# A change to a kernel

A Trainium2 kernel in Tile for eight cores. Each change is traced through the code before it is run; then its result is given, and at the end why.

## The inputs

From the reference program:

~~~python
D_MODEL = 1024
BATCH = 1
SEQ = 1024
DEPTH = 2
HEAD_DIM = 64
N_HEADS_GDN = D_MODEL // 2 // HEAD_DIM
N_HEADS_RWKV = D_MODEL // 2 // HEAD_DIM
W_GDN = N_HEADS_GDN * HEAD_DIM
W_RWKV = N_HEADS_RWKV * HEAD_DIM
CONV_WIDTH = 4
GDN_CHUNK = 64
RWKV_DECAY_LORA = 64
RWKV_ICLR_LORA = 64
RWKV_GATE_LORA = 128
RWKV_GN_EPS = 64e-5
RWKV_IN = 3 * W_RWKV + RWKV_DECAY_LORA + RWKV_ICLR_LORA + RWKV_GATE_LORA
AB_IN = 4 * W_GDN + 2 * N_HEADS_GDN + RWKV_IN
AB_SPLITS = [3 * W_GDN, 4 * W_GDN, 4 * W_GDN + N_HEADS_GDN, 4 * W_GDN + 2 * N_HEADS_GDN]
RWKV_SPLITS = [W_RWKV, 2 * W_RWKV, 3 * W_RWKV, 3 * W_RWKV + RWKV_DECAY_LORA,
               3 * W_RWKV + RWKV_DECAY_LORA + RWKV_ICLR_LORA]
N_HEADS_RET = 8
RET_KEY_DIM = D_MODEL // N_HEADS_RET
RET_VAL_DIM = 2 * RET_KEY_DIM
W_RET_V = N_HEADS_RET * RET_VAL_DIM
RET_IN = 2 * D_MODEL + 2 * W_RET_V
RET_SPLITS = [D_MODEL, 2 * D_MODEL, 2 * D_MODEL + W_RET_V]
RET_CHUNK = 128
RET_GN_EPS = 1e-6
D_FF = 4 * D_MODEL
~~~

The reference program's inputs, by name, type and shape, before any split over the cores:

~~~text
x: bfloat16 [1, 1024, 1024]
norm_mix_pre: bfloat16 [2, 1024]
norm_mix_post: bfloat16 [2, 1024]
norm_mlp_pre: bfloat16 [2, 1024]
norm_mlp_post: bfloat16 [2, 1024]
mlp_w_up: bfloat16 [2, 1024, 4096]
mlp_w_down: bfloat16 [2, 4096, 1024]
ab_w_in: bfloat16 [1, 1024, 3856]
gdn_conv_w: bfloat16 [1, 4, 1536]
gdn_a_log: bfloat16 [1, 8]
gdn_dt_bias: bfloat16 [1, 8]
gdn_norm_w: bfloat16 [1, 64]
rwkv_mu: bfloat16 [1, 1792]
rwkv_w0: bfloat16 [1, 512]
rwkv_w2: bfloat16 [1, 64, 512]
rwkv_a0: bfloat16 [1, 512]
rwkv_a2: bfloat16 [1, 64, 512]
rwkv_g2: bfloat16 [1, 128, 512]
rwkv_k_k: bfloat16 [1, 512]
rwkv_k_a: bfloat16 [1, 512]
rwkv_r_k: bfloat16 [1, 8, 64]
rwkv_ln_w: bfloat16 [1, 512]
rwkv_ln_b: bfloat16 [1, 512]
ab_w_out: bfloat16 [1, 1024, 1024]
ret_w_in: bfloat16 [1, 1024, 6144]
ret_gn_w: bfloat16 [1, 2048]
ret_w_out: bfloat16 [1, 2048, 1024]
~~~

## The kernel

This version passes the check below. Parts that the changes do not touch are left out, as marked.

~~~python
import numpy as np
import ml_dtypes
from concourse import mybir
import concourse.bass as bass
from concourse.kernels.custom_comms import mesh
F32 = mybir.dt.float32
BF = mybir.dt.bfloat16
A = mybir.AluOpType
AF = mybir.ActivationFunctionType
# ... lines 10 to 16 stand in the diff
        "gdn_a_log": (None, c8),
        "gdn_dt_bias": (None, c8),
        "rwkv_k_k": (None, c8),
        "rwkv_k_a": (None, c8),
        "rwkv_r_k": (None, c8, None),
        "rwkv_ln_w": (None, c8),
        "rwkv_ln_b": (None, c8),
        "ret_gn_w": (None, c8),
# ... lines 25 to 47 stand in the diff
    perm = np.zeros((128, 128))
    for j in range(64):
        perm[2 * j + 1, 2 * j] = -1.0
        perm[2 * j, 2 * j + 1] = 1.0
    bits["perm"] = perm
    bits["caus"] = (i[:, None] <= i[None, :])
    off, o, arrs = {}, 0, []
    for k, v in bits.items():
        v = np.asarray(v, np.float32)
        off[k] = (o, o + v.shape[1])
        o += v.shape[1]
        arrs.append(v)
    cb = np.concatenate(arrs, 1).astype(ml_dtypes.bfloat16)
# ... lines 61 to 69 stand in the diff
        bsel[p, p, 0] = 1.0
        bsel[p, 8 + p, 1] = 1.0
        if p:
            prev[p, p - 1, 0] = 1.0
    ang = (1.0 / (10000.0 ** np.linspace(0.0, 1.0, 64))).astype(np.float32)
    th = (np.arange(1024, dtype=np.float32)[None, :] * ang[:, None]).astype(np.float64)
    cs = np.repeat(np.cos(th), 2, 0)
    sn = np.repeat(np.sin(th), 2, 0)
    rope = np.concatenate([cs, sn], 1)
    lg = np.log1p(-np.exp2(-5.0 - np.arange(8)))
    tt = np.arange(1024) + 1
    gam = np.concatenate([np.exp(lg[:, None] * tt), np.exp(-lg[:, None] * tt) * 128 ** -0.5], 1)
    bf = ml_dtypes.bfloat16
    return dict(id=ident.astype(bf), cb=cb, sel=sel.astype(bf), colc=colc, bsel=bsel.astype(bf), prev=prev.astype(bf),
                rope=rope.astype(bf), gam=gam.astype(bf)), off
def kernel(tc, ins, outs):
    nc = tc.nc
    V, S, G, PE = nc.vector, nc.scalar, nc.gpsimd, nc.tensor
# ... lines 88 to 93 left out
    TT, TS, STT, CP, MM = V.tensor_tensor, V.tensor_scalar, V.scalar_tensor_tensor, V.tensor_copy, PE.matmul
    GT = G.tensor_tensor
# ... lines 96 to 100 left out
    def ACT(out, in_, func, **kw):
        i = S.activation(out, in_, func, **kw)
        if func in (AF.Ln, AF.Exp, AF.Silu, AF.Tanh):
            if tab_now:
                tc.add_manual_dep(i.ins, tab_now[-1].ins.name, NOSYNC, reason="table set")
            tab_users.append(i)
        return i
    def table(name):
        p = S.preload_act_table_set(name)
# ... lines 110 to 115 left out
    with ExitStack() as es:
        CP_ = es.enter_context(tc.sbuf_pool(name="cst", bufs=1))
        RG = es.enter_context(tc.sbuf_pool(name="ring", bufs=6))
        PS = es.enter_context(tc.psum_pool(name="ps", bufs=4))
        def ps32(tag="pa"):
            return PS.tile([128, 512], F32, tag=tag, name="psf" + tag)
        def ps16(tag="pa"):
            return PS.tile([128, 1024], BF, tag=tag, name="psb" + tag)
        cb = CP_.tile([128, cn["cb"].shape[1]], BF, name="cb")
        identt = CP_.tile([128, 128], BF, name="identt")
        ident = identt[:]
        def C(k):
            return cb[:, off[k][0]:off[k][1]]
        mh = CP_.tile([128, 16], F32, name="mh")
        G.memset(mh[:], -0.5)
        eps6 = CP_.tile([128, 1], F32, name="eps6")
        eps64 = CP_.tile([128, 1], F32, name="eps64")
        G.memset(eps64[:], 64e-5)
        G.memset(eps6[:], 1e-6)
# ... lines 135 to 141 left out
        def ring(src, gate=None):
            t = RG.tile([128, 8, 1024], BF, tag="ring", name="rg")
            for h in range(2):
                d = DMA(out=t[:, h * 4:h * 4 + 4], in_=src[:, h * 4:h * 4 + 4, :])
                if gate is not None:
                    after(d, gate)
            return t
        def ring_up(layer, j, gate=None):
            return ring(ins["mlp_w_up"][layer].rearrange("(k p) f -> p k f", p=128)[:, :, j * 1024:(j + 1) * 1024], gate)
        def ring_down(layer, j, gate=None):
            return ring(ins["mlp_w_down"][layer, j * 1024:(j + 1) * 1024, :].rearrange("(i p) d -> p i d", p=128), gate)
        def rsq(P, ss, n, scale, eps):
            t = P.tile([128, n], F32, name="rsqa", bufs=2)
            TS(out=t[:], in0=ss, scalar1=scale, scalar2=eps, op0=A.mult, op1=A.add)
            r = P.tile([128, n], F32, name="rsqb", bufs=2)
            GT(out=r[:], in0=t[:], in1=mh[:, 0:n], op=A.pow)
            return r
        def rstd(P, ss, np_=128, n=1, scale=1.0 / 1024, eps=None, name="rst"):
            t = P.tile([128, n], F32, name=name + "a", bufs=2)
            ACT(t[0:np_], ss, AF.Ln, scale=scale, bias=(eps6 if eps is None else eps)[0:np_])
            o = P.tile([128, n], F32, name=name + "b", bufs=2)
# ... lines 163 to 169 left out
        def fl(t):
            return t.rearrange("p a b -> p (a b)")
# ... lines 172 to 194 left out
        def junction(P, f, wpost, hin, scl, wpre):
# ... lines 196 to 199 left out
            for i in range(2):
                sl = slice(i * 512, (i + 1) * 512)
# ... lines 202 to 211 left out
            for i in range(2):
                sl = slice(i * 512, (i + 1) * 512)
# ... lines 214 to 229 left out
        def mlp(P, uo, ups, downs):
            hT = P.tile([128, 32, 128], BF, name="hT")
            for b in range(8):
                w = ups[b // 2]
                p = ps32("pa")
# ... lines 235 to 238 left out
                rl = P.tile([128, 512], BF, name="rl", bufs=3)
                ACT(rl[:], p[:], AF.Relu)
                TT(out=hT[:, b * 4:(b + 1) * 4].rearrange("p a b -> p (a b)"), in0=rl[:], in1=rl[:], op=A.mult)
            f = [ps32("pb"), ps32("pb")]
# ... lines 243 to 246 left out
        with tc.sbuf_pool(name="m0", bufs=1) as P:
            esG = ExitStack()
            PG = esG.enter_context(tc.sbuf_pool(name="m0g", bufs=1))
            esA = ExitStack()
            PA = esA.enter_context(tc.sbuf_pool(name="m0a", bufs=1))
# ... lines 252 to 255 left out
            nc.scalar.dma_start(out=ident, in_=cd["id"][:, :])
# ... lines 257 to 261 left out
            win = [PA.tile([128, 8, MT_[T]], BF, name="win%d" % T) for T in range(4)]
            def wload(T, j, o):
                DMA(out=win[T][:, :, j * 64:(j + 1) * 64], in_=wr[:, :, bass.ds(pid * 64 + o, 64)])
# ... lines 265 to 282 left out
            G.memset(cw[:], 0.0)
            G.memset(cw[64:128, 1, 3:4], 1.0)
            G.memset(dg3[:], 0.0)
# ... lines 286 to 305 left out
            G.memset(w2p[64:128, 0, :], 0.0)
            G.memset(w2p[0:64, 1, :], 0.0)
            G.memset(wa0[:], 0.0)
# ... lines 309 to 313 left out
            DMA(out=cb[:], in_=cd["cb"][:, :])
            ab = P.tile([128, 2], BF, name="ab")
            DMA(out=ab[:, 0:1], in_=ins["gdn_a_log"][0].partition_broadcast(128))
            DMA(out=ab[:, 1:2], in_=ins["gdn_dt_bias"][0].partition_broadcast(128))
# ... lines 318 to 324 stand in the diff
                DMA(out=rows[:, i, :], in_=ins[nm][0].partition_broadcast(128))
            DMA(out=rows[:, 5, :], in_=ins["rwkv_r_k"][0, 0].partition_broadcast(128))
            DMA(out=xown[:], in_=xf[bass.ds(pid * 128, 128), :])
            for nm in ("norm_mix_post", "norm_mlp_post"):
                wn[nm, 0] = bcrow(CP_, ins[nm][0], 1024, "%s%d" % (nm, 0), nc.sync)
            def rb(i, n=8):
                return rows[:, i, :].unsqueeze(1).to_broadcast([128, n, 64])
            wcol = CP_.tile([128, 4, 8], BF, name="wcol")
            p = ps16("pb")
            PE.transpose(p[:, 0:32], nrow[:], ident[0:32, 0:32])
            CP(wcol[:].rearrange("p a b -> p (a b)"), p[:, 0:32])
            def wscale(w, m, l, tt):
                tt(out=w, in0=w, in1=wcol[:, l, :].unsqueeze(2).to_broadcast([128, 8, m]), op=A.mult)
            def norm_rows(x, np_, nm):
                sqd = PA.tile([128, 1024], BF, name="sqd")
                ss = PA.tile([128, 1], F32, name="xss", bufs=3)
                ACT(sqd[0:np_], x, AF.Square, accum_out=ss[0:np_])
                r = rstd(PA, ss[0:np_], np_)
                u = PA.tile([128, 1024], BF, name="xu", bufs=2)
                TS(out=u[0:np_], in0=x, scalar1=r[0:np_], scalar2=None, op0=A.mult)
                return u
            def front(n):
                u = norm_rows(xp[n // 2][:, n % 2], 128, n)
                p = ps16("pb")
                for k in range(8):
                    PE.transpose(p[:, k * 128:(k + 1) * 128], u[:, k * 128:(k + 1) * 128], ident)
                CP(fl(uT[:, n]), p[:])
            pc = []
            for T in range(4):
                t = PA.tile([128, 1028], BF, name="pc%d" % T, tag="xp%d" % T)
                G.memset(t[:, 0:3], 0.0)
                pc.append(t)
            def proj(T, h):
                p = ps32("pa")
                m = MT_[T]
                for k in range(8):
                    MM(p[0:m, :], lhsT=win[T][:, k, :], rhs=uT[:, 4 * h:4 * h + 4, k, :], start=(k == 0), stop=(k == 7))
                (CP if h == 0 else S.copy)(pc[T][0:m, 3 + 512 * h:515 + 512 * h], p[0:m, :])
# ... lines 363 to 365 left out
            wscale(win[0][:], 128, 0, GT)
            wscale(win[1][:], 128, 0, GT)
            for T in range(2):
                GT(out=dgc[:, T], in0=ident.unsqueeze(1).to_broadcast([128, 4, 128]), in1=cw[:, T, :].unsqueeze(2).to_broadcast([128, 4, 128]), op=A.mult)
            wscale(win[3][:], 80, 0, GT)
# ... lines 371 to 376 left out
            for (d, m, c) in ((dg2, 128, 0), (dg3, 64, 1)):
                GT(out=d[0:m, 0, 0:m], in0=ident[0:m, 0:m], in1=mu[0:m, c:c + 1].to_broadcast([m, m]), op=A.mult)
                GT(out=d[0:m, 1, 0:m], in0=ident[0:m, 0:m], in1=d[0:m, 0, 0:m], op=A.subtract)
            wscale(win[2][:], 128, 0, GT)
# ... lines 381 to 383 left out
            uown = PA.tile([128, 8, 129], BF, name="uown", tag="xu", bufs=2)
            p = ps32("pb")
            for k in range(8):
                MM(p[:, k:k + 1], lhsT=u8[0:8, k * 128:(k + 1) * 128], rhs=oh[:], start=True, stop=True)
            CP(uown[:, :, 0:1], p[:, 0:8].unsqueeze(2))
            CP(uown[:, :, 1:129], uT[:, bass.ds(pidV, 1), :, :].rearrange("p o k t -> p (o k) t"))
            p = ps32("pb")
# ... lines 391 to 393 left out
            rp = PA.tile([128, 2, 129], F32, name="rp", tag="xu", bufs=2)
            CP(rp[:], p[:].rearrange("p (a b) -> p a b", b=256)[:, :, 0:129])
            xs = PA.tile([128, 2, 128], F32, name="xs", tag="xu", bufs=2)
            TT(out=xs[:], in0=rp[:, :, 0:128], in1=rp[:, :, 1:129], op=A.subtract)
            for j in range(2):
                STT(out=xs[:, j], in0=xs[:, j], scalar=mu[:, 2 + j:3 + j], in1=rp[:, j, 1:129], op0=A.mult, op1=A.add)
# ... lines 400 to 402 left out
            CP(lin[64:128], xs[64:128, 0])
            ACT(gin[:], xs[:, 1], AF.Tanh, scale=0.5)
            TS(out=gin[:], in0=gin[:], scalar1=0.5, scalar2=0.5, op0=A.mult, op1=A.add)
            ls = PA.tile([128, 8, 256], BF, name="ls", tag="winl")
            thf = PA.tile([128, 8, 64], F32, name="thf", tag="sqd")
            for j in range(2):
                p = ps32("pb")
                MM(p[:], lhsT=C("row0"), rhs=wa0[:, j, :], start=True, stop=False)
                MM(p[:], lhsT=lin[:], rhs=w2p[:, j, :], start=False, stop=True)
                dst = thf[:] if j == 0 else ls[:, :, 128:192]
                ACT(dst, p[:].rearrange("p (a b) -> p a b", b=64), AF.Tanh, scale=0.5)
            CP(ls[:, :, 0:64], thf[:])
            TT(out=ls[:, :, 64:128], in0=thf[:], in1=ls[:, :, 0:64], op=A.subtract)
            p = ps32("pb")
            MM(p[:], lhsT=gin[:], rhs=g2[:], start=True, stop=True)
            S.copy(ls[:, :, 192:256], p[:].rearrange("p (a b) -> p a b", b=64))
            lr = P.tile([128, 8, 256], BF, name="lr")
            mesh.tile_mesh_alltoall_device(tc, lr[:], ls[:], replica_groups=GROUPS)
            kv = P.tile([128, 8, 128], BF, name="kv")
            qz = P.tile([128, 8, 128], BF, name="qz")
            def conv(T, dst, b):
                p = ps32("pa")
                for i in range(4):
                    n = b * 4 + i
                    for j in range(4):
                        MM(p[:, i * 128:(i + 1) * 128], lhsT=pc[T][:, n * 128 + j:n * 128 + j + 128], rhs=dgc[:, T, j, :], start=(j == 0), stop=(j == 3))
                ACT(fl(dst[:, b * 4:b * 4 + 4]), p[:], AF.Silu)
# ... lines 430 to 437 left out
            for b in range(2):
                p = ps32("pb")
# ... lines 440 to 444 left out
                CP(ba[:, b * 4:b * 4 + 4], pv[:, :, 64:66])
                CP(vr[:, b * 4:b * 4 + 4], pv[:, :, 0:64])
            for h in range(2):
                proj(2, h)
            for b in range(2):
                p = ps32("pb")
                for i in range(4):
                    n = b * 4 + i
# ... lines 453 to 463 stand in the diff
            P = esB.enter_context(tc.sbuf_pool(name="m0b", bufs=1, reuse_waits="tile"))
            esE = ExitStack()
            PEr = esE.enter_context(tc.sbuf_pool(name="m0e", bufs=1, reuse_waits="tile"))
            def cb3(ap, n=8):
                return ap.unsqueeze(2).to_broadcast([128, n, 64])
            beta = PG.tile([128, 8], F32, name="beta")
            ACT(beta[:], ba[:, :, 0], AF.Tanh, scale=0.5)
            TS(out=beta[:], in0=beta[:], scalar1=0.5, scalar2=0.5, op0=A.mult, op1=A.add)
            nbeta = PG.tile([128, 8], F32, name="nbeta")
            TS(out=nbeta[:], in0=beta[:], scalar1=-1.0, scalar2=None, op0=A.mult)
            table(LNEXP)
            xa_ = PG.tile([128, 8], F32, name="xa_")
            TT(out=xa_[:], in0=ba[:, :, 1], in1=ab[:, 1:2].to_broadcast([128, 8]), op=A.add)
            nab = PG.tile([128, 8], F32, name="nab")
            STT(out=nab[:], in0=xa_[:], scalar=-1.0, in1=xa_[:], op0=A.mult, op1=A.min)
            sq = PG.tile([128, 8, 64], BF, name="sqk", tag="Ug")
            ssg = PG.tile([128, 16], F32, name="ssg")
            GT(out=sq[:], in0=kv[:, :, 0:64], in1=kv[:, :, 0:64], op=A.mult)
            V.tensor_reduce(out=ssg[:, 0:8], in_=sq[:], axis=AX.X, op=A.add)
            sq = PG.tile([128, 8, 64], BF, name="sqq")
            GT(out=sq[:], in0=qz[:, :, 0:64], in1=qz[:, :, 0:64], op=A.mult)
            V.tensor_reduce(out=ssg[:, 8:16], in_=sq[:], axis=AX.X, op=A.add)
            TS(out=ssg[:], in0=ssg[:], scalar1=1e-6, scalar2=None, op0=A.add)
            ea = PG.tile([128, 1], F32, name="ea")
            ACT(ea[:], ab[:, 0:1], AF.Exp)
            sp = PG.tile([128, 8], F32, name="sp")
            ACT(sp[:], nab[:], AF.Exp)
            ACT(sp[:], sp[:], AF.Ln, bias=1.0)
            lnr = PG.tile([128, 16], F32, name="lnr")
            ACT(lnr[:], ssg[:], AF.Ln)
            TS(out=lnr[:, 0:8], in0=lnr[:, 0:8], scalar1=-0.5, scalar2=None, op0=A.mult)
            TS(out=lnr[:, 8:16], in0=lnr[:, 8:16], scalar1=-0.5, scalar2=-float(np.log(8.0)), op0=A.mult, op1=A.add)
            gg = PG.tile([128, 8], F32, name="gg")
            STT(out=gg[:], in0=xa_[:], scalar=0.0, in1=sp[:], op0=A.max, op1=A.add)
            TS(out=gg[:], in0=gg[:], scalar1=ea[:], scalar2=-1.0, op0=A.mult, op1=A.mult)
            pg = ps32("pa")
# ... lines 500 to 506 stand in the diff
            nrA = PG.tile([128, 8], F32, name="nrA")
            TS(out=nrA[:], in0=rAB[:, 0:8], scalar1=-1.0, scalar2=None, op0=A.mult)
            sx = PG.tile([128, 16], F32, name="sx")
            TT(out=sx[:, 0:8], in0=pg[:, 0:8], in1=lnr[:, 0:8], op=A.add)
            TT(out=sx[:, 8:16], in0=pg[:, 8:16], in1=lnr[:, 0:8], op=A.add)
# ... lines 512 to 521 stand in the diff
            CP(ghl[0:16, 0, :], pgt[0:16, 0:128])
            TT(out=glo[:], in0=pgt[0:16, 0:128], in1=ghl[0:16, 0, :], op=A.subtract)
            CP(ghl[0:16, 1, :], glo[:])
            gcm = PG.tile([64, 2, 8, 128], BF, name="gcm")
            for j, src in enumerate((kv, qz)):
                p = ps16("pa")
                for n in range(8):
                    PE.transpose(p[0:64, n * 128:(n + 1) * 128], src[:, n, 0:64], ident)
                (CP if j == 0 else S.copy)(fl(gcm[:, j]), p[0:64, :])
            El = PG.tile([128, 8, 128], BF, name="El", tag="Zg")
            Eu = PG.tile([128, 8, 128], BF, name="Eu", tag="Tg")
            Xg = PG.tile([128, 8, 128], BF, name="Xg")
            atT = PG.tile([128, 8, 128], BF, name="atT")
            for nm, dst, out_, j in (("negl", El, Xg, 0), ("negu", Eu, atT, 1)):
                for b in range(2):
                    p = ps32("pa")
                    for i in range(4):
# ... lines 539 to 541 left out
                        MM(o, lhsT=ident, rhs=C(nm), start=True, stop=False)
                        MM(o, lhsT=sel[:, so_:so_ + 128], rhs=ghl[:, 0, :], start=False, stop=False)
                        MM(o, lhsT=sel[:, so_:so_ + 128], rhs=ghl[:, 1, :], start=False, stop=True)
                    for i in range(4):
                        n = b * 4 + i
                        o = p[:, i * 128:(i + 1) * 128]
                        if j == 0:
                            ACT(dst[:, n, :], o, AF.Exp, scale=-1.0, bias=sx[:, n:n + 1])
                        else:
                            ACT(dst[:, n, :], o, AF.Exp, scale=1.0, bias=nrA[:, n:n + 1])
                    p = ps32("pa")
                    for i in range(4):
                        n = b * 4 + i
                        MM(p[:, i * 128:(i + 1) * 128], lhsT=gcm[:, 0, n, :], rhs=gcm[:, j, n, :], start=True, stop=True)
# ... lines 556 to 560 left out
                    if j == 1:
                        TT(out=fl(out_[:, b * 4:b * 4 + 4]), in0=p[:], in1=fl(dst[:, b * 4:b * 4 + 4]), op=A.mult)
# ... lines 563 to 565 left out
            gz = P.tile([128, 8, 64], BF, name="gz")
            sb8 = P.tile([128, 8], F32, name="sb8")
            TT(out=sb8[:], in0=es_[:, 0:8], in1=nbeta[:], op=A.mult)
            TT(out=Rg[:, :, 0:64], in0=kv[:, :, 0:64], in1=cb3(sb8[:]), op=A.mult)
            TT(out=Rg[:, :, 64:128], in0=kv[:, :, 64:128], in1=cb3(beta[:]), op=A.mult)
# ... lines 571 to 617 stand in the diff
            GT(out=kkr[:], in0=kr, in1=rb(0), op=A.mult)
            sq = PEr.tile([128, 8, 64], BF, name="sqr")
            GT(out=sq[:], in0=kkr[:], in1=kkr[:], op=A.mult)
            ssr = P.tile([128, 8], F32, name="ssr")
            V.tensor_reduce(out=ssr[:], in_=sq[:], axis=AX.X, op=A.add)
# ... lines 623 to 625 left out
            ta = lr[:, :, 128:192]
            gate = lr[:, :, 192:256]
            an = PEr.tile([128, 8, 64], BF, name="an", tag="an")
            gate_inst = TS(out=an[:], in0=ta, scalar1=-0.5, scalar2=-0.5, op0=A.mult, op1=A.add)
# ... lines 630 to 632 left out
            TS(out=am[:], in0=ta, scalar1=0.5, scalar2=-0.5, op0=A.mult, op1=A.add)
            GT(out=am[:], in0=am[:], in1=rb(1), op=A.mult)
            kp = PEr.tile([128, 8, 64], BF, name="kp")
            STT(out=kp[:], in0=am[:], scalar=1.0, in1=kr, op0=A.add, op1=A.mult)
            pi = ps32("pb")
            px = ps32("pb")
            pr = ps32("pb")
            for q, nm in ((pi, "tri_i"), (px, "tri_e"), (pr, "tri_r")):
                MM(q[:], lhsT=C(nm), rhs=lr[:, :, 0:64], start=True, stop=False)
                MM(q[:], lhsT=C(nm), rhs=lr[:, :, 64:128], start=False, stop=True)
            cbias = colc
            e_in = PEr.tile([128, 8, 64], BF, name="e_in")
            e_ex = PEr.tile([128, 8, 64], BF, name="e_ex")
            e_mi = PEr.tile([128, 8, 64], BF, name="e_mi")
            e_ha = PEr.tile([128, 8, 64], BF, name="e_ha")
            ACT(fl(e_mi[:]), pi[:], AF.Exp, scale=0.5 * EM5, bias=cbias[:, 2:3])
            ACT(fl(e_in[:]), pi[:], AF.Exp, scale=-0.5 * EM5, bias=cbias[:, 0:1])
            ACT(fl(e_ex[:]), px[:], AF.Exp, scale=-0.5 * EM5, bias=cbias[:, 1:2])
# ... lines 651 to 663 stand in the diff
            bt = PEr.tile([128, 8, 64], BF, name="bt")
            kh = P.tile([128, 8, 64], BF, name="kh")
# ... lines 666 to 671 stand in the diff
                TT(out=Rr[:, sl, 0:64], in0=kk[:, sl], in1=e_ex[:, sl], op=A.mult)
                TT(out=kt[:, sl], in0=kp[:, sl], in1=e_mi[:, sl], op=A.mult)
                TT(out=rt[:, sl], in0=r_[:, sl], in1=e_in[:, sl], op=A.mult)
                for n2 in (2 * b, 2 * b + 1):
                    p = ps16("pb")
                    for q in range(2):
                        n = n2 * 2 + q
                        for j, src in enumerate((Rr[:, n, 0:64], rt[:, n, :], kt[:, n, :], bt[:, n, :])):
                            PE.transpose(p[0:64, (q * 4 + j) * 128:(q * 4 + j + 1) * 128], src, ident)
                    (CP if n2 % 2 == 0 else S.copy)(rcm[:, n2 * 2:n2 * 2 + 2].rearrange("p a b c -> p (a b c)"), p[0:64, :])
                for n in range(4 * b, 4 * b + 4):
                    p = ps32("pb")
# ... lines 684 to 690 stand in the diff
            GT(out=rk1[:], in0=r_, in1=kp[:], op=A.mult)
            GT(out=rk1[:], in0=rk1[:], in1=rb(5), op=A.mult)
            bon = P.tile([128, 8], F32, name="bon")
            V.tensor_reduce(out=bon[:], in_=rk1[:], axis=AX.X, op=A.add)
            lwg = P.tile([128, 8, 64], BF, name="lwg")
            tg = P.tile([128, 8, 64], BF, name="tg")
            GT(out=lwg[:], in0=gate, in1=rb(2), op=A.mult)
# ... lines 698 to 704 stand in the diff
            CP(Rr[:, :, 64:128], p[:].rearrange("p (a b) -> p a b", b=64))
            wout = RG.tile([128, 8, 1024], BF, tag="ring", name="rg")
            wod = ins["ab_w_out"][0]
            for h in range(2):
                d = DMA(out=wout[64 * h:64 * h + 64], in_=wod[512 * h:512 * h + 512, :].rearrange("(r p) d -> p r d", p=64))
# ... lines 710 to 714 left out
            P2 = esS.enter_context(tc.sbuf_pool(name="m0s", bufs=1, reuse_waits="tile"))
            def solve(nm, U, R, lh, arT, lq, dg, tag, k2=None, v2=None):
                WU = (PG if nm == "g" else P).tile([128, 8, 128], BF, name="WU", tag="T" + nm)
                for b in range(2):
                    p = ps32(tag)
                    for i in range(4):
                        n = b * 4 + i
# ... lines 722 to 742 stand in the diff
                        n = b * 4 + i
                        o = slice(i * 128, i * 128 + 128)
                        MM(p[0:64, o], lhsT=lq[:, n, :], rhs=ident, start=True, stop=False)
                        MM(p[0:64, o], lhsT=WU[:, n, 0:64], rhs=arT(n), start=False, stop=True)
                    S.copy(fl(QT[:, b * 4:b * 4 + 4]), p[0:64, :])
                return WU, AT, NN, QT
            sol = {}
            sol["g"] = solve("g", Ug, Rg, kd, lambda n: atT[:, n, :], qe, dgg, "pa")
# ... lines 751 to 761 stand in the diff
            def outputs(h):
                sl = slice(h * 4, h * 4 + 4)
                yg = ps32("pa")
                yr = ps32("pb")
                WUg, _, _, QTg = sol["g"]
                WUr, _, _, QTr = sol["r"]
                for i in range(4):
# ... lines 769 to 783 stand in the diff
                V.tensor_reduce(out=so[:], in_=sqf[:], axis=AX.X, op=A.add)
                ro = rstd(P2, so[:], 128, 4, 1.0 / 64, None, "rg")
                t1 = P2.tile([128, 4, 64], BF, name="t1", bufs=2)
                mv = P2.tile([128, 4, 2], F32, name="mv", bufs=2)
                for i in range(4):
                    bs = P2.tile([128, 6], F32, name="bs", bufs=4)
                    V.bn_stats(out=bs[:], in_=yr[:, i * 64:i * 64 + 64])
                    V.bn_aggr(out=mv[:, i, :], in_=bs[:])
                ro2 = rstd(P2, mv[:, :, 1], 128, 4, 1.0, eps64, "rr")
                t2 = P2.tile([128, 4, 64], BF, name="t2", bufs=2)
                TT(out=t1[:], in0=yg[:, 0:256].rearrange("p (a b) -> p a b", b=64), in1=cb3(ro[:], 4), op=A.mult)
                TT(out=ob[:, sl, 0:64], in0=t1[:], in1=gz[:, sl], op=A.mult)
                TT(out=t2[:], in0=yr[:, 0:256].rearrange("p (a b) -> p a b", b=64), in1=mv[:, :, 0:1].to_broadcast([128, 4, 64]), op=A.subtract)
                t3 = P2.tile([128, 4, 64], BF, name="t3", bufs=2)
                TT(out=t3[:], in0=lwg[:, sl], in1=cb3(ro2[:], 4), op=A.mult)
                TT(out=t2[:], in0=t2[:], in1=t3[:], op=A.mult)
                TT(out=ob[:, sl, 64:128], in0=t2[:], in1=tg[:, sl], op=A.add)
                p = ps16("pa")
# ... lines 802 to 819 stand in the diff
            mesh.tile_mesh_alltoall_device(tc, oall[:], ocm[:], replica_groups=GROUPS)
            f = [ps32("pb"), ps32("pb")]
            for r in range(8):
                for i in range(2):
                    MM(f[i][:], lhsT=oall[:, r, :], rhs=wout[:, r, i * 512:(i + 1) * 512], start=(r == 0), stop=(r == 7))
# ... lines 825 to 827 left out
        with tc.sbuf_pool(name="m1", bufs=1, reuse_waits="tile") as P:
# ... lines 829 to 842 left out
            for nm in ("norm_mix_post", "norm_mlp_post"):
                wn[nm, 1] = bcrow(P, ins[nm][1], 1024, "%s%d" % (nm, 1), nc.sync)
# ... lines 845 to 847 left out
            for a in range(2):
                for b in range(2):
                    G.tensor_tensor(out=tab[:, a, b, :], in0=rope[:, b, :], in1=gam[:, a, :], op=A.mult)
            for j in range(3):
                GT(out=wri[:, :, j * 256:(j + 1) * 256], in0=wri[:, :, j * 256:(j + 1) * 256], in1=wcol[:, 1, :].unsqueeze(2).to_broadcast([128, 8, 256]), op=A.mult)
# ... lines 853 to 858 left out
            CP(rr[:, 1:2], inv[:])
# ... lines 860 to 862 left out
            ACT(rr[:, 0:1], lms[:], AF.Exp, scale=-0.5)
            rra = P.tile([128, 8, 3], F32, name="rra")
            exchange([(uTh[i][:].rearrange("p r k t -> p r (k t)"), uo1[:, 4 * i:4 * i + 4].rearrange("p k t -> p (k t)")) for i in range(2)]
                     + [(rra[:], rr[:])], repeat="R p f -> S p R f")
            qk = P.tile([128, 2, 1024], BF, name="qk")
            pq = [[ps32("pa"), ps32("pa")], [ps32("pa"), ps32("pa")]]
# ... lines 869 to 873 left out
            for a in (1, 0):
                for h in range(2):
                    sl = slice(h * 512, h * 512 + 512)
                    raw = P.tile([128, 512], BF, name="raw", bufs=2)
                    S.copy(raw[:], pq[a][h][:])
                    t0 = P.tile([128, 512], BF, name="rt0", bufs=2)
                    t1 = P.tile([128, 512], BF, name="rt1", bufs=2)
                    TT(out=t1[:], in0=raw[:], in1=tab[:, a, 1, sl], op=A.mult)
                    TT(out=t0[:], in0=raw[:], in1=tab[:, a, 0, sl], op=A.mult)
                    p = ps32("pb")
                    MM(p[:], lhsT=C("perm"), rhs=t1[:], start=True, stop=False)
                    MM(p[:], lhsT=ident, rhs=t0[:], start=False, stop=True)
                    S.copy(qk[:, a, sl], p[:])
# ... lines 887 to 892 left out
            caus = C("caus").unsqueeze(1).to_broadcast([128, 4, 128])
            def vg(n):
                p = ps32("pa")
                for k in range(8):
                    MM(p[:], lhsT=uTh[k // 4][:, n, k % 4, :], rhs=wri[:, k, 256:768], start=(k == 0), stop=(k == 7))
                v_ = P.tile([128, 256], BF, name="vv", bufs=4)
                g_ = P.tile([128, 256], BF, name="gw", bufs=4)
                ACT(v_[:], p[:, 0:256], AF.Copy, scale=rra[:, n, 1:2])
                ACT(g_[:], p[:, 256:512], AF.Silu, scale=rra[:, n, 0:1])
                GT(out=g_[:], in0=g_[:], in1=gnw[:], op=A.mult)
                vv.append(v_)
                gw.append(g_)
            def kt_sc(b):
                p = ps16("pb")
                for i in range(4):
                    n = b * 4 + i
                    PE.transpose(p[:, i * 128:(i + 1) * 128], qk[:, 1, n * 128:(n + 1) * 128], ident)
                S.copy(fl(ktm[:, b * 4:b * 4 + 4]), p[:, 0:512])
                p = ps32("pb")
# ... lines 912 to 976 left out
~~~

## The check

Each version is built for the chip and then run in the instruction-level simulator with its race detector on. The run must end, and the outputs must be finite and agree with the reference within bounds. A version can fail by a data race, a semaphore race, a deadlock, NaN or inf, wrong values, a read of memory that it has not written, or a refusal by the build. The simulator fills memory that was never written with NaN and refuses most reads of bytes that still belong to an earlier tile. Tile gives a tile its slot at its first write; tiles of one tag take their slots in the order in which the code first writes them, while other ready work may be reordered; a deadlock over slots is found when the kernel is built.

## Change 1, to the kernel above

~~~diff
--- before.py
+++ after.py
@@ -10,7 +10,7 @@
 AX = mybir.AxisListType
 GROUPS = [list(range(8))]
 EM5 = float(np.exp(-0.5))
-LVL = (1, 2, 4, 8, 16, 32)
+LVL = (1, 2, 4, 8, 16)
 def input_shard_spec():
     c8 = ("core_a", "core_b", "hbm")
     return {
@@ -25,23 +25,23 @@
     }
 def _consts():
     i = np.arange(128)
-    blk = (i[:, None] // 64) == (i[None, :] // 64)
-    up_s = (i[:, None] < i[None, :]) & blk
-    up_i = (i[:, None] <= i[None, :]) & blk
-    lo_s = (i[:, None] > i[None, :]) & blk
+    up_s = i[:, None] < i[None, :]
+    up_i = i[:, None] <= i[None, :]
+    lo_s = i[:, None] > i[None, :]
     ident = np.eye(128)
     bits = {}
     bits["tri_i"], bits["tri_r"] = up_i, lo_s
-    bits["indE"] = np.repeat((i < 64)[:, None], 64, 1)
-    bits["indO"] = np.repeat((i >= 64)[:, None], 64, 1)
+    bits["ones"] = np.ones((128, 64))
     bits["tri_e"] = up_s
     bits["mrw"] = np.concatenate([up_s, up_i, up_i, lo_s], 1)
     bits["negl"] = np.where(lo_s, 0.0, 30000.0)
     bits["negu"] = np.where(up_i, 0.0, -30000.0)
+    q = np.arange(32)
     for s in LVL:
-        b = i // s
+        b = q // s
         m = (b[:, None] == b[None, :] + 1) & (b[:, None] % 2 == 1)
-        bits["lv%d" % s] = m if s == 1 else m.T
+        bits["lv%d" % s] = np.tile(m.T, (4, 1))
+    bits["id32"] = np.tile(np.eye(32), (4, 1))
     row0 = np.zeros((128, 128))
     row0[0] = 1.0
     bits["row0"] = row0
@@ -61,9 +61,9 @@
     sel = np.zeros((16, 16 * 128))
     for n in range(16):
         sel[n, n * 128:(n + 1) * 128] = 1.0
-    t = i % 64
+    t = i
     colc = np.stack([-0.5 * EM5 * (t + 1), -0.5 * EM5 * t, 0.5 * EM5 * (t + 1),
-                     -0.5 * EM5 * (63 - t), np.full(128, -0.5 * EM5 * 64), i < 64, i >= 64], 1).astype(np.float32)
+                     -0.5 * EM5 * (127 - t), np.full(128, -0.5 * EM5 * 128)], 1).astype(np.float32)
     bsel = np.zeros((8, 16, 2))
     prev = np.zeros((8, 8, 1))
     for p in range(8):
@@ -318,7 +318,7 @@
             sel = P.tile([128, 16 * 128], BF, name="sel")
             G.memset(sel[:], 0.0)
             DMA(out=sel[0:16], in_=cd["sel"][:, :])
-            colc = P.tile([128, 7], F32, name="colc")
+            colc = P.tile([128, 5], F32, name="colc")
             DMA(out=colc[:], in_=cd["colc"][:, :])
             rows = P.tile([128, 6, 64], BF, name="rows")
             for i, nm in enumerate(["rwkv_k_k", "rwkv_k_a", "rwkv_ln_w", "rwkv_ln_b", "gdn_norm_w"]):
@@ -453,11 +453,9 @@
                     for j in range(2):
                         MM(p[:, i * 128:(i + 1) * 128], lhsT=pc[2][:, n * 128 + 2 + j:n * 128 + 130 + j], rhs=dg2[:, j, :], start=(j == 0), stop=(j == 1))
                 S.copy(fl(rkr[:, b * 4:b * 4 + 4]), p[:])
-            cf = PG.tile([128, 512], F32, name="cf")
-            G.tensor_copy(cf[:, 0:384], cb[:, 0:384])
-            G.tensor_copy(cf[:, 384:512], ident)
-            indb = PG.tile([128, 2], BF, name="indb")
-            CP(indb[:], colc[:, 5:7])
+            cf = PG.tile([128, 448], F32, name="cf")
+            G.tensor_copy(cf[:, 0:320], cb[:, 0:320])
+            G.tensor_copy(cf[:, 320:448], ident)
             esA.close()
             esB = ExitStack()
             P0 = P
@@ -500,7 +498,6 @@
             MM(pg[:, 0:8], lhsT=cf[:, 0:128], rhs=gg[:], start=True, stop=True)
             MM(pg[:, 8:16], lhsT=cf[:, 128:256], rhs=gg[:], start=True, stop=True)
             MM(pg[0:64, 16:24], lhsT=cf[:, 256:320], rhs=gg[:], start=True, stop=True)
-            MM(pg[0:64, 24:32], lhsT=cf[:, 320:384], rhs=gg[:], start=True, stop=True)
             rAB = PG.tile([128, 16], F32, name="rAB")
             TT(out=rAB[:, 0:8], in0=pg[:, 0:8], in1=lnr[:, 0:8], op=A.subtract)
             TT(out=rAB[:, 8:16], in0=pg[:, 0:8], in1=lnr[:, 8:16], op=A.add)
@@ -512,10 +509,10 @@
             es_ = PG.tile([128, 24], F32, name="es_")
             ACT(es_[:, 0:16], sx[:], AF.Exp)
             ACT(es_[:, 16:24], rAB[:, 8:16], AF.Exp)
-            bd = PG.tile([64, 2, 8], F32, name="bd")
-            ACT(bd[:].rearrange("p a b -> p (a b)"), pg[0:64, 16:32], AF.Exp)
+            bd = PG.tile([64, 8], F32, name="bd")
+            ACT(bd[:], pg[0:64, 16:24], AF.Exp)
             pgt = ps32("pa")
-            PE.transpose(pgt[0:16, 0:128], rAB[:], cf[:, 384:512])
+            PE.transpose(pgt[0:16, 0:128], rAB[:], cf[:, 320:448])
             ghl = PG.tile([128, 2, 128], BF, name="ghl")
             G.memset(ghl[:], 0.0)
             glo = PG.tile([16, 128], F32, name="glo")
@@ -571,47 +568,77 @@
             GT(out=qe[:], in0=qz[:, :, 0:64], in1=cb3(es_[:, 16:24]), op=A.mult)
             GT(out=kd[:], in0=kv[:, :, 0:64], in1=cb3(es_[:, 8:16]), op=A.mult)
             GT(out=gz[:], in0=qz[:, :, 64:128], in1=rb(4), op=A.mult)
-            identf = cf[0:64, 384:448]
-            dgg = P.tile([64, 2, 8, 64], F32, name="dgg")
-            GT(out=dgg[:].rearrange("p a b c -> p (a b) c"), in0=identf.unsqueeze(1).to_broadcast([64, 16, 64]),
-               in1=bd[:].rearrange("p a b -> p (a b)").unsqueeze(2).to_broadcast([64, 16, 64]), op=A.mult)
-            def inverse(nm, PI, X, tag, steps):
-                Xf = X(slice(0, 8))
-                T = PI.tile([128, 8, 128], BF, name="T", tag="T" + nm)
+            identf = cf[0:64, 320:384]
+            dgg = P.tile([64, 8, 64], F32, name="dgg")
+            GT(out=dgg[:], in0=identf.unsqueeze(1).to_broadcast([64, 8, 64]), in1=bd[:].unsqueeze(2).to_broadcast([64, 8, 64]), op=A.mult)
+            id32 = C("id32")
+            def inverse(nm, PI, X, tag):
+                cur = None
+                for s in LVL:
+                    p = ps32(tag)
+                    for n in range(8):
+                        for j in range(4):
+                            r = slice(32 * j, 32 * j + 32)
+                            MM(p[r, n * 32:n * 32 + 32], lhsT=X(n)[r, r], rhs=id32[r] if cur is None else cur[r, 0, n, :], start=True, stop=True, tile_position=(32 * j, 32 * j))
+                    Z = PI.tile([128, 8, 32], BF, name="Z", tag="Zi" + nm, bufs=2)
+                    TT(out=Z[:], in0=p[:, 0:256].rearrange("p (a b) -> p a b", b=32), in1=C("lv%d" % s).unsqueeze(1).to_broadcast([128, 8, 32]), op=A.mult)
+                    p = ps32(tag)
+                    for j in range(4):
+                        r = slice(32 * j, 32 * j + 32)
+                        rhs = id32[r].unsqueeze(1).to_broadcast([32, 16, 32]) if cur is None else cur[r].rearrange("p a b c -> p (a b c)")
+                        MM(p[r, :], lhsT=id32[r], rhs=rhs, start=True, stop=False, tile_position=(32 * j, 32 * j), skip_group_check=True)
+                    for w in range(2):
+                        for n in range(8):
+                            for j in range(4):
+                                r = slice(32 * j, 32 * j + 32)
+                                t_ = id32[r] if cur is None else cur[r, 1, n, :]
+                                o = w * 256 + n * 32
+                                MM(p[r, o:o + 32], lhsT=Z[r, n, :] if w else t_, rhs=t_ if w else Z[r, n, :], start=False, stop=True, tile_position=(32 * j, 32 * j), skip_group_check=True)
+                    cur = PI.tile([128, 2, 8, 32], BF, name="UT", tag="UT" + nm, bufs=2)
+                    for w in range(2):
+                        S.copy(fl(cur[:, w]), p[:, w * 256:w * 256 + 256])
                 U = PI.tile([128, 8, 128], BF, name="U", tag="U" + nm)
-                Z = PI.tile([128, 8, 128], BF, name="Z", tag="Z" + nm)
-                bc = lambda ap, k: ap.unsqueeze(1).to_broadcast([128, k, 128])
+                p = ps32(tag)
+                for n in range(8):
+                    for r1 in (0, 64):
+                        a, b = slice(r1, r1 + 32), slice(r1 + 32, r1 + 64)
+                        MM(p[a, n * 32:n * 32 + 32], lhsT=X(n)[b, a], rhs=cur[b, 0, n, :], start=True, stop=True, tile_position=(r1 + 32, r1))
+                V1 = PI.tile([128, 8, 32], BF, name="V1", tag="Zi" + nm, bufs=2)
+                for r1, cp in ((64, CP), (0, S.copy)):
+                    cp(fl(V1[r1:r1 + 32]), p[r1:r1 + 32, 0:256])
                 for b in range(2):
-                    sl = slice(b * 4, b * 4 + 4)
-                    TT(out=T[:, sl], in0=X(sl), in1=bc(C("lv1"), 4), op=A.mult)
-                    TT(out=T[:, sl], in0=T[:, sl], in1=bc(ident, 4), op=A.add)
-                    p = ps16(tag)
+                    p = ps32(tag)
                     for i in range(4):
-                        PE.transpose(p[:, i * 128:(i + 1) * 128], T[:, b * 4 + i, :], ident)
-                    S.copy(fl(U[:, sl]), p[:, 0:512])
-                for s in LVL[1:]:
-                    ps = []
-                    for b in range(2):
-                        p = ps32(tag)
-                        for i in range(4):
-                            n = b * 4 + i
-                            MM(p[:, i * 128:(i + 1) * 128], lhsT=X(n), rhs=U[:, n, :], start=True, stop=True)
-                        TT(out=Z[:, b * 4:b * 4 + 4], in0=p[:].rearrange("p (a b) -> p a b", b=128), in1=bc(C("lv%d" % s), 4), op=A.mult)
-                    for b in range(2):
-                        p = ps32(tag)
-                        for i in range(4):
-                            n = b * 4 + i
-                            MM(p[:, i * 128:(i + 1) * 128], lhsT=ident, rhs=U[:, n, :], start=True, stop=False)
-                            MM(p[:, i * 128:(i + 1) * 128], lhsT=T[:, n, :], rhs=Z[:, n, :], start=False, stop=True)
-                        S.copy(fl(U[:, b * 4:b * 4 + 4]), p[:])
-                    if s != LVL[-1]:
-                        for b in range(2):
-                            p = ps16(tag)
-                            for i in range(4):
-                                PE.transpose(p[:, i * 128:(i + 1) * 128], U[:, b * 4 + i, :], ident)
-                            (CP if b == 0 else S.copy)(fl(T[:, b * 4:b * 4 + 4]), p[:, 0:512])
+                        for j in range(4):
+                            r = slice(32 * j, 32 * j + 32)
+                            MM(p[r, i * 128:i * 128 + 128], lhsT=cur[r, 1, b * 4 + i, :], rhs=ident[r], start=True, stop=True, tile_position=(32 * j, 32 * j))
+                    (CP if b == 0 else S.copy)(fl(U[:, b * 4:b * 4 + 4]), p[:])
+                p = ps32(tag)
+                for n in range(8):
+                    for r1 in (0, 64):
+                        a = slice(r1, r1 + 32)
+                        MM(p[a, n * 32:n * 32 + 32], lhsT=cur[a, 1, n, :], rhs=V1[a, n, :], start=True, stop=True, tile_position=(r1, r1))
+                    MM(p[32:64, 256 + n * 32:256 + n * 32 + 32], lhsT=V1[0:32, n, :], rhs=cur[0:32, 1, n, :], start=True, stop=True, tile_position=(0, 32))
+                T10 = PI.tile([128, 8, 32], BF, name="T10", tag="Zi" + nm, bufs=2)
+                for r1, cp in ((64, CP), (0, S.copy)):
+                    cp(U[r1:r1 + 32, :, r1 + 32:r1 + 64], p[r1:r1 + 32, 0:256].rearrange("p (a b) -> p a b", b=32))
+                CP(fl(T10[32:64]), p[32:64, 256:512])
+                V2 = PI.tile([64, 8, 64], BF, name="V2", tag="V2" + nm)
+                p = ps32(tag)
+                for n in range(8):
+                    MM(p[0:64, n * 64:n * 64 + 64], lhsT=X(n)[64:128, 0:64], rhs=U[64:128, n, 64:128], start=True, stop=True)
+                for b, cp in ((0, CP), (1, S.copy)):
+                    cp(fl(V2[:, b * 4:b * 4 + 4]), p[0:64, b * 256:b * 256 + 256])
+                p = ps32(tag)
+                for n in range(8):
+                    o = slice(n * 64, n * 64 + 64)
+                    MM(p[0:32, o], lhsT=cur[0:32, 1, n, :], rhs=V2[0:32, n, :], start=True, stop=False, tile_position=(0, 0))
+                    MM(p[0:32, o], lhsT=T10[32:64, n, :], rhs=V2[32:64, n, :], start=False, stop=True, tile_position=(32, 0))
+                    MM(p[32:64, o], lhsT=cur[32:64, 1, n, :], rhs=V2[32:64, n, :], start=True, stop=True, tile_position=(32, 32))
+                for b, cp in ((0, CP), (1, S.copy)):
+                    cp(U[0:64, b * 4:b * 4 + 4, 64:128], p[0:64, b * 256:b * 256 + 256].rearrange("p (a b) -> p a b", b=64))
                 return U
-            Ug = inverse("g", PG, lambda n: Xg[:, n, :], "pa", None)
+            Ug = inverse("g", PG, lambda n: Xg[:, n, :], "pa")
             r_ = rkr[:, :, 0:64]
             kr = rkr[:, :, 64:128]
             kkr = PEr.tile([128, 8, 64], BF, name="kkr")
@@ -651,13 +678,12 @@
             ACT(fl(e_ha[:]), pr[:], AF.Exp, scale=-0.5 * EM5, bias=cbias[:, 3:4])
             pd = ps32("pb")
             for n in range(8):
-                MM(pd[0:64, n * 2:n * 2 + 2], lhsT=lr[:, n, 0:64], rhs=indb[:], start=True, stop=False)
-                MM(pd[0:64, n * 2:n * 2 + 2], lhsT=lr[:, n, 64:128], rhs=indb[:], start=False, stop=True)
-            Dr = P.tile([64, 2, 8], F32, name="Dr")
-            ACT(Dr[:].rearrange("p q n -> p n q"), pd[0:64, 0:16].rearrange("p (n q) -> p n q", q=2), AF.Exp, scale=-0.5 * EM5, bias=cbias[0:64, 4:5])
-            dgr = P.tile([64, 2, 8, 64], F32, name="dgr")
-            GT(out=dgr[:].rearrange("p a b c -> p (a b) c"), in0=identf.unsqueeze(1).to_broadcast([64, 16, 64]),
-               in1=Dr[:].rearrange("p a b -> p (a b)").unsqueeze(2).to_broadcast([64, 16, 64]), op=A.mult)
+                MM(pd[0:64, n:n + 1], lhsT=lr[:, n, 0:64], rhs=C("ones")[:, 0:1], start=True, stop=False)
+                MM(pd[0:64, n:n + 1], lhsT=lr[:, n, 64:128], rhs=C("ones")[:, 0:1], start=False, stop=True)
+            Dr = P.tile([64, 8], F32, name="Dr")
+            ACT(Dr[:], pd[0:64, 0:8], AF.Exp, scale=-0.5 * EM5, bias=cbias[0:64, 4:5])
+            dgr = P.tile([64, 8, 64], F32, name="dgr")
+            GT(out=dgr[:], in0=identf.unsqueeze(1).to_broadcast([64, 8, 64]), in1=Dr[:].unsqueeze(2).to_broadcast([64, 8, 64]), op=A.mult)
             Rr = P.tile([128, 8, 128], BF, name="Rr", tag="Rr")
             rt = P.tile([128, 8, 64], BF, name="rt")
             kt = PEr.tile([128, 8, 64], BF, name="kt")
@@ -666,6 +692,8 @@
             bh = P.tile([128, 8, 64], BF, name="bh")
             rcm = PEr.tile([64, 8, 4, 128], BF, name="rcm")
             gm = P.tile([128, 8, 512], BF, name="gm")
+            G.memset(gm[:], 0.0)
+            mrw = C("mrw").bitcast(mybir.dt.uint16)
             for b in range(2):
                 sl = slice(b * 4, b * 4 + 4)
                 TT(out=bt[:, sl], in0=bn[:, sl], in1=e_mi[:, sl], op=A.mult)
@@ -684,7 +712,7 @@
                     MM(p[:, 0:256], lhsT=rcm[:, n, 2, :], rhs=fl(rcm[:, n, 0:2, :]), start=True, stop=True)
                     MM(p[:, 256:384], lhsT=rcm[:, n, 3, :], rhs=rcm[:, n, 1, :], start=True, stop=True)
                     MM(p[:, 384:512], lhsT=rcm[:, n, 0, :], rhs=rcm[:, n, 3, :], start=True, stop=True)
-                    TT(out=gm[:, n, :], in0=p[:], in1=C("mrw"), op=A.mult)
+                    V.copy_predicated(out=gm[:, n, :], mask=mrw, data=p[:])
             GT(out=kh[:], in0=kp[:], in1=e_ha[:], op=A.mult)
             GT(out=bh[:], in0=bn[:], in1=e_ha[:], op=A.mult)
             rk1 = PEr.tile([128, 8, 64], BF, name="rk1", tag="sqr")
@@ -698,7 +726,7 @@
             GT(out=tg[:], in0=vr[:], in1=cb3(bon[:]), op=A.mult)
             GT(out=tg[:], in0=tg[:], in1=rb(3), op=A.add)
             GT(out=tg[:], in0=tg[:], in1=gate, op=A.mult)
-            Ur = inverse("r", P, lambda n: gm[:, n, 384:512], "pb", None)
+            Ur = inverse("r", P, lambda n: gm[:, n, 384:512], "pb")
             p = ps32("pb")
             for n in range(8):
                 MM(p[:, n * 64:(n + 1) * 64], lhsT=gm[:, n, 0:128], rhs=vr[:, n, :], start=True, stop=True)
@@ -722,21 +750,19 @@
                         MM(p[:, i * 128:(i + 1) * 128], lhsT=U[:, n, :], rhs=R[:, n, :], start=True, stop=True)
                     (CP if b == 0 else S.copy)(fl(WU[:, b * 4:b * 4 + 4]), p[:])
                 AT = dg
-                NN = (PG if nm == "g" else P2).tile([64, 2, 8, 64], F32, name="NN", tag="gcm" if nm == "g" else "NNr")
+                NN = (PG if nm == "g" else P2).tile([64, 8, 64], F32, name="NN", tag="gcm" if nm == "g" else "NNr")
                 QT = (PG if nm == "g" else P).tile([64, 8, 128], BF, name="QT", tag="Z" + nm)
-                for q in range(2):
-                    pp = slice(q * 64, q * 64 + 64)
-                    p = ps32(tag)
-                    for n in range(8):
-                        MM(p[0:64, n * 64:(n + 1) * 64], lhsT=WU[pp, n, 0:64], rhs=lh[pp, n, :], start=True, stop=True)
-                    TT(out=fl(AT[:, q]), in0=p[0:64, :], in1=fl(dg[:, q]), op=A.add)
-                    p = ps32(tag)
-                    for n in range(8):
-                        o = slice(n * 64, (n + 1) * 64)
-                        if v2 is not None:
-                            MM(p[0:64, o], lhsT=k2[pp, n, :], rhs=v2[pp, n, :], start=True, stop=False)
-                        MM(p[0:64, o], lhsT=lh[pp, n, :], rhs=WU[pp, n, 64:128], start=(v2 is None), stop=True)
-                    S.copy(fl(NN[:, q]), p[0:64, :])
+                p = ps32(tag)
+                for n in range(8):
+                    MM(p[0:64, n * 64:(n + 1) * 64], lhsT=WU[:, n, 0:64], rhs=lh[:, n, :], start=True, stop=True)
+                TT(out=fl(AT[:]), in0=p[0:64, :], in1=fl(dg[:]), op=A.add)
+                p = ps32(tag)
+                for n in range(8):
+                    o = slice(n * 64, (n + 1) * 64)
+                    if v2 is not None:
+                        MM(p[0:64, o], lhsT=k2[:, n, :], rhs=v2[:, n, :], start=True, stop=False)
+                    MM(p[0:64, o], lhsT=lh[:, n, :], rhs=WU[:, n, 64:128], start=(v2 is None), stop=True)
+                S.copy(fl(NN[:]), p[0:64, :])
                 for b in range(2):
                     p = ps32(tag)
                     for i in range(4):
@@ -751,11 +777,11 @@
             sol["r"] = solve("r", Ur, Rr, bh, lambda n: gm[:, n, 256:384], rt, dgr, "pb", k2=kh, v2=vr)
             stt, sb = {}, {}
             for nm in ("g", "r"):
-                st = P2.tile([64, 16, 64], F32, name="st", tag="st" + nm)
+                st = P2.tile([64, 8, 64], F32, name="st", tag="st" + nm)
                 G.memset(st[:, 0, :], 0.0)
-                G.tensor_copy(st[:, 1, :], sol[nm][2][:, 0, 0, :])
+                G.tensor_copy(st[:, 1, :], sol[nm][2][:, 0, :])
                 stt[nm] = st
-                t = P2.tile([64, 16, 64], BF, name="sb", tag="sb" + nm)
+                t = P2.tile([64, 8, 64], BF, name="sb", tag="sb" + nm)
                 sb[nm] = t
             ob = P2.tile([128, 8, 128], BF, name="ob")
             ocm = P2.tile([128, 8, 128], BF, name="ocm")
@@ -769,15 +795,13 @@
                     n = h * 4 + i
                     o = slice(i * 64, i * 64 + 64)
                     MM(yg[:, o], lhsT=atT[:, n, :], rhs=WUg[:, n, 64:128], start=True, stop=False)
-                    MM(yg[0:64, o], lhsT=QTg[:, n, 0:64], rhs=sb["g"][:, 2 * n, :], start=False, stop=True)
-                    MM(yg[64:128, o], lhsT=QTg[:, n, 64:128], rhs=sb["g"][:, 2 * n + 1, :], start=False, stop=True)
+                    MM(yg[:, o], lhsT=QTg[:, n, :], rhs=sb["g"][:, n, :], start=False, stop=True)
                 for i in range(4):
                     n = h * 4 + i
                     o = slice(i * 64, i * 64 + 64)
                     MM(yr[:, o], lhsT=gm[:, n, 128:256], rhs=vr[:, n, :], start=True, stop=False)
                     MM(yr[:, o], lhsT=gm[:, n, 256:384], rhs=WUr[:, n, 64:128], start=False, stop=False)
-                    MM(yr[0:64, o], lhsT=QTr[:, n, 0:64], rhs=sb["r"][:, 2 * n, :], start=False, stop=True)
-                    MM(yr[64:128, o], lhsT=QTr[:, n, 64:128], rhs=sb["r"][:, 2 * n + 1, :], start=False, stop=True)
+                    MM(yr[:, o], lhsT=QTr[:, n, :], rhs=sb["r"][:, n, :], start=False, stop=True)
                 sqf = P2.tile([128, 4, 64], F32, name="sqf", bufs=2)
                 ACT(fl(sqf[:]), yg[:, 0:256], AF.Square)
                 so = P2.tile([128, 4], F32, name="so", bufs=2)
@@ -802,18 +826,17 @@
                 for i in range(4):
                     PE.transpose(p[:, i * 128:(i + 1) * 128], ob[:, h * 4 + i, :], ident)
                 CP(fl(ocm[:, sl]), p[:, 0:512])
-            for c in range(1, 15):
-                n, q = c // 2, c % 2
+            for n in range(1, 7):
                 for nm, tag in (("g", "pa"), ("r", "pb")):
                     _, AT, NN, _ = sol[nm]
                     st = stt[nm]
                     p = ps32(tag)
-                    MM(p[0:64, 0:64], lhsT=AT[:, q, n, :], rhs=st[:, c, :], start=True, stop=True)
-                    TT(out=st[:, c + 1, :], in0=p[0:64, 0:64], in1=NN[:, q, n, :], op=A.add)
-                if c % 4 == 2:
+                    MM(p[0:64, 0:64], lhsT=AT[:, n, :], rhs=st[:, n, :], start=True, stop=True)
+                    TT(out=st[:, n + 1, :], in0=p[0:64, 0:64], in1=NN[:, n, :], op=A.add)
+                if n in (2, 6):
                     for nm in ("g", "r"):
-                        G.tensor_copy(sb[nm][:, c - 2:c + 2, :], stt[nm][:, c - 2:c + 2, :])
-                if c == 9:
+                        G.tensor_copy(sb[nm][:, (n - 2) // 4 * 4:n + 2, :], stt[nm][:, (n - 2) // 4 * 4:n + 2, :])
+                if n == 4:
                     outputs(0)
             outputs(1)
             oall = P2.tile([128, 8, 128], BF, name="oall")
~~~

### Trace

1. The hunks, in order.
 - `LVL` loses 32.
 - `_consts`: masks drop `blk`; `ones` replaces `indE`/`indO`; `lv%d` become [128,32]; `id32` is new; `colc` has 5 columns.
 - `cf` shrinks to 448 columns; `indb` goes.
 - `pg` loses columns 24:32; `bd` is [64,8].
 - `dgg` is [64,8,64]; `inverse` is rewritten with 32x32 PE tiles, tags `Zi`, `UT`, `V2`, `U`.
 - `pd`, `Dr`, `dgr` lose the half index.
 - `gm` gets a memset and `copy_predicated`.
 - `solve`, `st`, `sb`, `outputs` and the scan use 8 chunks of 128.

2. Column constants. The dict order gives tri_i 0:128, tri_r 128:256, ones 256:320. `cf[:, 0:320]` copies these and `cf[:, 320:448]` holds the identity, so `cf[:, 256:320]` is ones, the transpose operand `cf[:, 320:448]` is 128 wide, and `identf = cf[0:64, 320:384]` is eye(64). The printed readers of `colc` use columns 0 to 4. Names agree with their bytes.

3. Are decays right for chunks of 128? `bd` is exp of a 128-row sum on 64 partitions. `colc` uses t+1, t, 127-t and 128, matching the unblocked triangles. The largest exponent of `e_mi` is EM5*128 = 77.6, about 5e33, finite in bf16; `e_in` at worst is near 2e-34, still normal. Masked products can be very large; `copy_predicated` selects instead of multiplying.

4. `copy_predicated`: `G.memset(gm[:], 0.0)` writes all of `gm` first and Tile orders it before the vector write. The mask is bf16 1.0 = 0x3F80 or 0 seen as uint16, 512 wide, as is `p[:]`. One input is PSUM, one SBUF, out SBUF. The Trainium skill does not say which dtype mixes this operation takes; nothing printed contradicts it.

5. `inverse`, level s=1. `cur` is None, so the first products give X[r,r]^T per diagonal block; 8 blocks x 32 = 256 columns. The mask `m.T` keeps rows in an even sub-block and columns in the next: upper. Then a start=True matmul writes all 512 columns of quadrant j with 16 identities. Half w=0 adds T^T Z = UZ; half w=1 adds Z^T T. These are U and its transpose, as the recursion requires. With s=16 the last level, the 32-blocks are complete. Is `start=False` safe? The same quadrant was covered by the start=True matmul, so every bit is set and the adds accumulate.

6. Here row tile 32j writes column tile 32j, so for j=0..3 four row tiles write one bank in four different quadrants. The Trainium skill's PSUM page quotes AWS against different row tiles in one bank at the same time, but its measured collision is for the same bank x quadrant. This stage has distinct quadrants; it remains a lesser risk.

7. Slots. Tag `Zi` with 2 buffers: Z1 to Z5 take 0,1,0,1,0, V1 takes 1, T10 takes 0; each predecessor's readers are earlier matmuls. `UT` alternates; its fifth tile stays to the end with no later allocation. `Ug` reuses `sqk`, `Tg` runs Eu then WU, `Zg` runs El then QT, `gcm` then `NN`. Each earlier tile's reads precede in code. No slot cycle; each `p` is consumed before the fourth next one is needed.

8. Assembly of U. V1[a] = X[b,a]^T U_b for r1 = 0 and 64; V1 rows 0:32 and 64:96 are written and only those read. `ident[r]` places each T^T in its diagonal block, with zeros elsewhere in all 128 columns, so U has no unwritten byte. The off-diagonal block is U_a V1[a]. T10[32:64] = V1^T T_a, its transpose; only rows 32:64 are written and read. V2 = X[64:128,0:64]^T U[64:128,64:128], 8 x 64 = 512 columns in one bank. The algebra closes: rows 0:32 need A V2[0:32] + B V2[32:64], rows 32:64 need D V2[32:64].

9. How is that last sum formed? For n=0, o = 0:64:
 `MM(p[0:32, o], lhsT=cur[0:32, 1, n, :], ..., start=True, stop=False, tile_position=(0, 0))`
 `MM(p[0:32, o], lhsT=T10[32:64, n, :], ..., start=False, stop=True, tile_position=(32, 0))`
 Both write partitions 0:32, quadrant 0, the same bank, the same 64 fp32 columns, from row tiles 0 and 32. The two are adjacent on the TensorE queue, with no semaphore between. n=3 repeats it at 192:256 and n=7 at 448:512, and n+1's row-0 write follows row 32's in the same quadrant.

10. Does anything order the pair? Tile gives two TensorE instructions queue order only. The Trainium skill's TensorE page states that matmuls in different row groups run concurrently, starting about 4 ns apart, even though starts and ends stay in program order; start and end order does not prevent overlap. Its PSUM page reports that two TensorE writes from different row tiles of one tiling mode into one bank x quadrant raise `PSUM_COLLISION` at 4 or more fp32 columns. Here there are 64. The intervening (32,32) matmul comes after the pair and separates nothing inside it. The question stays open against the kernel.

11. Scan. n = 1..6 writes st[2]..st[7]; st[0] is zeroed, st[1] copied from NN[:,0]. At n=2 the slice is 0:4, with st[3] just written; at n=6 it is 4:8, with st[7] just written. `outputs(0)` at n=4 reads sb 0..3, `outputs(1)` reads 4..7. All are written first. In `solve` and `outputs` the full-partition operands are [128,64] against [128,64], and QT[:, n, :] gives 128 output rows.

12. `pd`: one column per n; start for n+1 clears bits but the finished column is no longer accumulated. Its 8 columns feed `Dr`.

13. Weighing: values, masks, slots and the scan close. The one place left is step 9, on every schedule, first for "g" and again for "r": two row tiles into the same bank and quadrant with only queue order. A PSUM bank conflict is the forecast; the remaining chance of a pass lies in the checker treating TensorE program order as sufficient.

Verdict before the run: it fails with a data race (chance of passing: 45 in 100).

### Result

The version failed with a data race.

~~~text
concourse.bass_interp.WorkerRaceCondition: Worker process crashed during simulation: 1 (exit code 1), 2 (exit code 1), 3 (exit code 1), 4 (exit code 1), 5 (exit code 1), 6 (exit code 1), 7 (exit code 1), 8 (exit code 1)
Worker 1 raised bass_rust.PsumBankConflict: PSUM bank conflict (core 0): PE WRITE(psfpa_1488) and the earlier PE WRITE(psfpa_1488) both use PSUM bank 5, partitions 0-31, and nothing orders them: the earlier instruction is PE instruction #2046 and engine PE is only synchronized with PE instructions through #1996. PSUM collision: two Tensor Engine matmuls from different row tiles (stationary operands at SBUF partitions 0 and 32, tiling mode 32x32) write the same PSUM bank quadrant (partitions 0-31 and 0-31) without ordering. The PE array runs different row tiles of one tiling mode concurrently;  [cut]
Prior Instruction I-1489 :  PE Matmult wait:S[DVE_88]>=103 out=[dt.float32@psfpa_1488_set:[[512, 32], [1, 64]]] in=[dt.bfloat16@V2_1476_set:[[512, 32], [1, 64]], dt.bfloat16@UT_1387_set+256:[[512, 32], [1, 32]]] start_tensor_calc=True stop_tensor_calc=False tile_size=(32, 32) tile_position=(0, 0) ldweights=False  layer=timed_kernel
Current Instruction I-1490 :  PE Matmult out=[dt.float32@psfpa_1488_set:[[512, 32], [1, 64]]] in=[dt.bfloat16@V2_1476_set+16384:[[512, 32], [1, 64]], dt.bfloat16@T10_1472_set+8192:[[256, 32], [1, 32]]] start_tensor_calc=False stop_tensor_calc=True tile_size=(32, 32) tile_position=(32, 0) ldweights=False  layer=timed_kernel
Prior Instruction Traceback:
File "kernel.py", line 641, in kernel
Ug = inverse("g", PG, lambda n: Xg[:, n, :], "pa")
File "kernel.py", line 635, in inverse
MM(p[0:32, o], lhsT=cur[0:32, 1, n, :], rhs=V2[0:32, n, :], start=True, stop=False, tile_position=(0, 0))
~~~

## Trying a fix

Step 9 found it: #2046 (I-1489, row tile 0) and I-1490 (row tile 32) write quadrant 0-31 of bank 5 in psfpa_1488. The message's tail is cut. One 64-row matmul over the assembled transpose removes the second row tile; the fifth level leaves a UT slot of that size.

~~~diff
--- before.py
+++ after.py
@@ -620,8 +620,11 @@
                         MM(p[a, n * 32:n * 32 + 32], lhsT=cur[a, 1, n, :], rhs=V1[a, n, :], start=True, stop=True, tile_position=(r1, r1))
                     MM(p[32:64, 256 + n * 32:256 + n * 32 + 32], lhsT=V1[0:32, n, :], rhs=cur[0:32, 1, n, :], start=True, stop=True, tile_position=(0, 32))
-                T10 = PI.tile([128, 8, 32], BF, name="T10", tag="Zi" + nm, bufs=2)
+                TL = PI.tile([64, 8, 64], BF, name="TL", tag="UT" + nm, bufs=2)
+                G.memset(TL[0:32, :, 32:64], 0.0)
+                for r1, cp in ((0, CP), (32, S.copy)):
+                    cp(TL[r1:r1 + 32, :, r1:r1 + 32], cur[r1:r1 + 32, 1])
                 for r1, cp in ((64, CP), (0, S.copy)):
                     cp(U[r1:r1 + 32, :, r1 + 32:r1 + 64], p[r1:r1 + 32, 0:256].rearrange("p (a b) -> p a b", b=32))
-                CP(fl(T10[32:64]), p[32:64, 256:512])
+                CP(TL[32:64, :, 0:32], p[32:64, 256:512].rearrange("p (a b) -> p a b", b=32))
                 V2 = PI.tile([64, 8, 64], BF, name="V2", tag="V2" + nm)
                 p = ps32(tag)
@@ -633,7 +636,5 @@
                 for n in range(8):
                     o = slice(n * 64, n * 64 + 64)
-                    MM(p[0:32, o], lhsT=cur[0:32, 1, n, :], rhs=V2[0:32, n, :], start=True, stop=False, tile_position=(0, 0))
-                    MM(p[0:32, o], lhsT=T10[32:64, n, :], rhs=V2[32:64, n, :], start=False, stop=True, tile_position=(32, 0))
-                    MM(p[32:64, o], lhsT=cur[32:64, 1, n, :], rhs=V2[32:64, n, :], start=True, stop=True, tile_position=(32, 32))
+                    MM(p[0:64, o], lhsT=TL[:, n, :], rhs=V2[:, n, :], start=True, stop=True)
                 for b, cp in ((0, CP), (1, S.copy)):
                     cp(U[0:64, b * 4:b * 4 + 4, 64:128], p[0:64, b * 256:b * 256 + 256].rearrange("p (a b) -> p a b", b=64))
~~~

TL holds T0, T10, T1 and a zeroed corner, so its transpose times V2 gives both row blocks from one row tile. TL takes 1024 bytes, the size of a UT tile, and the slot of the fourth one, whose readers all precede. No space is added. The remaining risk is a fault not yet reached: the predicated copy with PSUM data, or values in the 128-row RWKV chunks. Chance of passing: 74 in 100.

The patched version passed the check.

The run confirms that, with one 64-row product, both streams pass the check; the patched version was not run on a chip. It cures the fault, since TensorE forms the sum over both halves inside the array. It gives up the 32x32 tiling of this last product and adds a memset and two copies. The other tiled products of `inverse` keep different row tiles in different quadrants, so no other printed place needs mending.

## Why change 1 failed

Queue order between two TensorE instructions does not separate row tiles of one tiling mode, which run concurrently. They need different PSUM banks or quadrants, or an order of their own. The rule is from the Trainium skill's PSUM page, which measures error 1004 for such a pair at 4 or more fp32 columns, so a chip would be harmed. Before the change each product of `inverse` contracted over all 128 rows, so there was no second row tile.

The trace in hindsight. The forecast was right, for the right cause. Steps 9 and 10 decided it.

Step 7 stands: the matmuls that read `gcm` precede the call of `solve` that writes `NN`. Step 5 checks out: 16 identities times 32 columns is 512. Step 11 is false where it gives the full-partition operands of `solve` and `outputs` as [128,64] against [128,64]: `atT[:, n, :]` and `gm[:, n, 128:256]` in `outputs` are [128,128], and so is `U[:, n, :]` in `solve`. The contraction dimensions still agree, so the verdict does not turn on it.

Step 6's doubt, four row tiles in one bank but distinct quadrants, is settled for the simulator: those lines remain in the patched version. The pass also answers step 4's open dtype question there. Neither is a chip run.

To carry over. When a change splits matmuls into row tiles, check whether two products of one tiling mode with stationary operands in different row tiles write the same PSUM bank and quadrant, whether they accumulate or write disjoint columns; start/stop flags and queue order alone do not keep them apart.
